# A change to a kernel

A Trainium2 kernel in raw Bass. Each change is traced through the code before it is run; then its result is given, and at the end why.

## The inputs

From the reference program:

~~~python
D_MODEL = 1024
BATCH = 1
SEQ = 1024
DEPTH = 2
GRID_W = 64
CTX_LEN = 256
CHUNK = 128
A_HEADS = 4
A_HEAD_DIM = 128
A_W = A_HEADS * A_HEAD_DIM
B_GROUPS = 4
B_GROUP_DIM = 128
B_W = B_GROUPS * B_GROUP_DIM
AB_IN = 3 * A_W + 2 * B_W
AB_OUT = A_W + B_W
C_HEADS = 16
C_KV_HEADS = 4
C_GROUP = C_HEADS // C_KV_HEADS
C_HEAD_DIM = 64
C_Q_W = C_HEADS * C_HEAD_DIM
C_KV_W = C_KV_HEADS * C_HEAD_DIM
C_IN = 2 * C_Q_W + 2 * C_KV_W
WINDOW = 128
Q_BLOCK = 128
ROPE_BASE = 10000.0
NORM_EPS = 1e-6
NEG_INF = -1e30
N_EVEN = (DEPTH + 1) // 2
N_ODD = DEPTH // 2
DEPTH_2 = 1
D_MIX = D_MODEL
ATTN_WIDTH = D_MIX // 2
HEAD_DIM = 64
N_HEADS = ATTN_WIDTH // HEAD_DIM
CONV_WIDTH = D_MIX - ATTN_WIDTH
CONV_GROUPS = CONV_WIDTH // HEAD_DIM
CONV_K = 31
D_IN = 3 * ATTN_WIDTH + N_HEADS + 2 * CONV_WIDTH
D_FF = int(math.ceil((8 * D_MODEL / 3) / 256) * 256)
N_MOD = 6
EPS = 1e-6
_drawn_inputs = setup_inputs
def setup_inputs(seed=0):
    out = dict(first_inputs(seed))
    for name, value in second_inputs(seed + 1).items():
        if name != "x":
            out[name + "_2"] = value
    return out
def setup_inputs(seed=0):
    import zlib
    import numpy as np
    out = dict(_drawn_inputs(seed))
    spreads = {}
    factors = {'ctx': 4.029,
     'norm_g': 7.674,
     'ada_b': 2.875,
     'v_norm_g': 8.0,
     'spatial_b': 8.0,
     'sink_logit': 8.0,
     'final_g': 2.745,
     'conv_b_2': 40.727,
     'conv_ln_g_2': 16.024,
     'conv_ln_b_2': 64.0,
     'mix_pre_g_2': 3.199,
     'mix_post_g_2': 10.475,
     'ffn_pre_g_2': 3.107,
     'ffn_post_g_2': 12.303,
     'ada_b_2': 3.614}
    for name, (base, spread) in spreads.items():
        noise = np.random.default_rng([zlib.crc32(name.encode()), seed]).standard_normal(out[name].shape)
        drawn = base * np.exp(spread * noise) if base else spread * noise
        out[name] = __import__('jax').numpy.asarray(drawn.astype(out[name].dtype))
    for name, factor in factors.items():
        out[name] = (out[name] * factor).astype(out[name].dtype)
    return out
~~~

## The kernel

This version passes the check below. Parts that the changes do not touch are left out, as marked.

~~~python
import math
from contextlib import ExitStack
import numpy as np
import concourse.bass as bass
from concourse import mybir
F32 = mybir.dt.float32
F32R = mybir.dt.float32r
ALU = mybir.AluOpType
ACT = mybir.ActivationFunctionType
AX = mybir.AxisListType
P = 128
D = 1024
KT = D // P
T = 1024
C = 256
HALF = 512
NB_T = T // P
EPS = 1e-6
NEG = -1e30
# ... lines 20 to 49 left out
def shape_tables():
# ... lines 51 to 55 left out
        both = np.concatenate([np.cos(ang) * s, -np.sin(ang) * s], axis=1)
# ... lines 57 to 60 left out
    both = np.concatenate([np.cos(ang) * s, -np.sin(ang) * s], axis=1)
# ... lines 62 to 71 left out
    left = np.where(m >= q, 0.0, -NEG)
# ... lines 73 to 81 left out
def plan():
# ... lines 83 to 87 left out
        tl.append(dict(kind=kind, name=name, layer=layer, group=group, part=part, ws=ws, kts=kts,
                       mid=mid, last=last, h=h, **kw))
# ... lines 90 to 92 left out
        tl.append(dict(kind=kind, name=name, **kw))
    def ada_beside(*vs):
        return [(v, k, x, slot("raw", ("ada", v, k, x), None)) for v in vs for k in range(KT) for x in range(2)]
    def adav(v, n, first=KT):
# ... lines 97 to 200 left out
    def ada_pool(v, half):
        tiles = [(v, k, x, slot("raw", ("ada", v, k, x), None)) for k in range(4 * half, 4 * half + 4) for x in range(2)]
# ... lines 203 to 319 left out
    def hidden(ch, p, w, last=True, **kw):
        lin(("fi", ch, p), "fi", ch, p, w, last=last, **kw)
    def hidden_out(ch, p, w, last=True, gs=(0, 1)):
# ... lines 323 to 340 left out
    def ada_half(half):
        tiles = [(11, k, x, slot("raw", ("ada", 11, k, x), None)) for k in range(4 * half, 4 * half + 4) for x in range(2)]
# ... lines 343 to 396 left out
def program(nc, a, marks, old):
    TL, SLOTS = plan()
    ctx = ExitStack()
    with ctx:
        slab = ctx.enter_context(nc.sbuf_tensor("slab", [P, 227328 // 4], F32))
        base = [None]
        def at(name, shape, dt, off):
            return nc.alloc_sbuf_tensor_at(name, [P] + shape, dt, offset=BASE + off)
        BASE = 1152
        HREG, WREG, XREG = 0, 81920, 122880
        MREG = 163840
        HXH, HXL = at("HXH", [KT, T], F32R, HREG), at("HXL", [KT, T], F32R, HREG + 32768)
        HCH, HCL = at("HCH", [KT, C], F32R, HREG + 65536), at("HCL", [KT, C], F32R, HREG + 73728)
# ... lines 410 to 420 left out
        def small(name, shape, dt=F32):
# ... lines 422 to 435 left out
        IDF, IDR, ONF = small("IDF", [P]), small("IDR", [P], F32R), small("ONF", [P])
        MOD = small("MOD", [12, 2, KT])
        MX, SU, RC = ([small(f"{n}{b}", [4]) for b in range(2)] for n in ("MX", "SU", "RC"))
# ... lines 439 to 445 left out
        EX = o[0]
# ... lines 447 to 469 left out
        KS, VS = at("KS", [4, T + C], F32R, XREG), at("VS", [10, 4, P], F32R, XREG + 20480)
# ... lines 471 to 474 left out
        PB = [at(f"PB{b}", [4, 642], F32, HREG + 16384 + 10272 * b) for b in range(2)]
        PTH, PTL = at("PTH", [5, HALF], F32R, HREG + 36928), at("PTL", [5, HALF], F32R, HREG + 47168)
# ... lines 477 to 482 stand in the diff
        CSUM, CRST = at("CSUM", [T], F32, M), at("CRST", [T], F32, M + 4096)
        CSQ = [at(f"CSQ{b}", [T], F32, M + 8192 + 4096 * b) for b in range(2)]
# ... lines 485 to 510 left out
        PS = ctx.enter_context(nc.psum_tensor("PS", [P, 8, HALF], F32))
# ... lines 512 to 524 left out
        def did(semaphore, *names, by=1):
            counts[semaphore.name] = counts.get(semaphore.name, 0) + by
            for n in names:
                marks[n] = (semaphore, counts[semaphore.name])
        def so_far(semaphore):
            return counts[semaphore.name]
        def upto(*name):
            return of(*name)[1]
        def of(*name):
            name = name[0] if len(name) == 1 else name
            if not old:
                return products_done, 1
            s, v = old[name]
            return semaphores[s.name], v
# ... lines 539 to 542 left out
        products_done, scalar_done = sem("products_done"), sem("scalar_done")
        vector_done, gpsimd_done = sem("vector_done"), sem("gpsimd_done")
# ... lines 545 to 561 left out
        rq_loaded, g_loaded, ot_stored, nb_loaded = (
            [sem(f"{n}{b}") for b in range(2)]
            for n in ("rq_loaded", "g_loaded", "ot_stored", "nb_loaded"))
        HOME = {e["name"]: e["home"] for e in TL if e.get("home")}
# ... lines 566 to 625 left out
        PV_LAG, OTT_AT, OTA_AT = {"c": 3, "f": 2}, {"c": 11, "f": 13}, {"c": 13, "f": 14}
        PT_RING = {"c": 5, "f": 8}
        def spread(which):
            steps = 32 if which == "c" else 16
            tiles = {}
            for z in range(steps):
                n = tcount(z + 1, which) - tcount(z, which)
                for x, u in enumerate(AT[which][n]):
                    tiles.setdefault(4 * z + u, []).append((z, x))
# ... lines 635 to 640 stand in the diff
            return max(TB[which][z, x] for x in range(tile_count(z, which)))
        def weights_of(z, i4):
            return (PB2E, PB2O)[z % 2][z // 2 % 2][i4]
        def step_at(u, at, steps):
            z = (u - at) // 4
            return z if (u - at) % 4 == 0 and 0 <= z < steps else None
# ... lines 647 to 686 left out
        cur, only = 0, None
# ... lines 688 to 728 left out
        def bank(name, b, n=HALF, p0=0, p1=P):
# ... lines 730 to 754 left out
        def x_rows(part, tb, n=1):
# ... lines 756 to 773 left out
        CO_STARTS = (131, 132)
# ... lines 775 to 779 left out
        def store_out(queue, part, tb, x, g=slice(0, 2)):
# ... lines 781 to 786 left out
        def _(sp):
            with nc.allow_non_contiguous_dma(reason="small parameters"):
                sp.dma_start(IDF[:, :], a["t_ident"]).then_inc(rows_loaded, 16)
# ... lines 790 to 824 left out
            def load_q(b):
                kv, hf = b // 2, b % 2
                if b < 2:
                    for j in range(4):
                        sp.wait_ge(q_stored[j], upto("qst", ("q", 1, "h1"), j))
                if b == 1:
                    sp.wait_ge(products_done, upto("job", ("g", 1, "h1")))
                if b >= 2:
                    sp.wait_ge(products_done, upto("sc", "c", 16 * (b - 1) - 1))
                for x in range(2):
                    for half in range(2):
                        src = QXD[x][64 * half:64 * half + 64, 2 * kv:2 * kv + 2, hf * HALF:(hf + 1) * HALF]
                        for o_ in (slice(0, 64), slice(64, P)):
                            sp.dma_start(QS[b % 2][x][o_, half:4:2, :].bitcast(F32), src).then_inc(rq_loaded[b % 2], 16)
                            did(rq_loaded[b % 2], ("rql", b), by=16)
# ... lines 840 to 846 stand in the diff
                    sp.wait_ge(vector_done, upto("XW", 1))
                    sp.wait_ge(products_done, upto("job", ("g", 1, "h1")))
                sp.dma_start(GT[b % 2][:, :, :],
                             GD[:, 2 * kv:2 * kv + 2, hf * HALF:(hf + 1) * HALF]).then_inc(g_loaded[b % 2], 16)
                did(g_loaded[b % 2], ("gl", b), by=16)
            def load_qk(hd):
# ... lines 853 to 861 left out
                for dst, src in ((QH2, QHD), (QL2, QLD), (KS2, None)):
                    for o_, kd in ((slice(0, 64), KHD), (slice(64, P), KLD)):
                        sp.dma_start(dst[b][o_, :].bitcast(F32), (kd if src is None else src)[own_, p_, :]).then_inc(qk_loaded[b], 16)
                        did(qk_loaded[b], ("qkl", hd), by=16)
            def load_nb(hd):
                if hd >= 2:
                    sp.wait_ge(vector_done, upto("mx", "f", 4 * (2 * (hd - 2) + 1) + 3))
# ... lines 869 to 898 left out
            def load_rows(n):
                if n == 1:
                    sp.wait_ge(products_done, upto("sc", "c", 111))
                else:
                    sp.wait_ge(vector_done, upto("mx", "f", 55))
                for pair in range(4 if n == 1 else 2):
                    if n == 1:
                        sp.wait_ge(ot_stored[0], upto("ost", "c", 2 * pair))
                    elif pair == 0:
                        sp.wait_ge(ot_stored[0], upto("ost", "f", 0))
                        sp.wait_ge(ot_stored[1], upto("ost", "f", 1))
                    else:
                        sp.wait_ge(ot_stored[0], upto("ost", "f", 2))
                        sp.wait_ge(ot_stored[1], upto("ost", "f", 3, 0))
# ... lines 913 to 934 stand in the diff
                if f == 8:
                    store_v()
# ... lines 937 to 944 left out
                    load_rows(2)
# ... lines 946 to 1010 left out
        def _(pool):
            g = nc.gpsimd
            def split(n):
                r, m = RPOS[n], HALF
                pool.wait_ge(raw_loaded[r], upto("raw", n))
                if SLOTS[n][1][:2] == ("b2", "f"):
# ... lines 1017 to 1019 left out
                    g.tensor_tensor(WFL[:, :], RAW[:, r, 0:8 * KT], WFH[:, :].bitcast(F32), ALU.subtract).then_inc(gpsimd_done, 1)
# ... lines 1021 to 1042 left out
                g.tensor_tensor(WL[:, sw, 0:m], raw_of(n)[:, 0:m], WH[:, sw, 0:m].bitcast(F32), ALU.subtract).then_inc(gpsimd_done, 1)
# ... lines 1044 to 1060 left out
            def ada_tile(v, k, x, n):
                acc, cond = ada_acc(v, None, x)[:, :], CS[:, k, 2:3] if v >= 6 else CS[:, k, 0:1]
                pool.wait_ge(raw_loaded[RPOS[n]], upto("raw", n))
                if k == 0:
                    g.tensor_scalar(acc, raw_of(n), cond, 0.0, ALU.mult, ALU.add).then_inc(gpsimd_done, 1)
                else:
                    pool.wait_ge(gpsimd_done, so_far(gpsimd_done))
                    tmp = ATMP[1 if v < 8 else 0 if v < 11 else 2][:, :]
                    g.tensor_scalar(tmp, raw_of(n), cond, 0.0, ALU.mult, ALU.add).then_inc(gpsimd_done, 1)
                    did(gpsimd_done, ("ada_product", v, k, x))
                    pool.wait_ge(gpsimd_done, upto("ada_product", v, k, x))
                    g.tensor_tensor(acc, tmp, acc, ALU.add).then_inc(gpsimd_done, 1)
                did(gpsimd_done, ("ada_acc", v, None, k, x), ("rawfree", n))
            def page_weights(e):
# ... lines 1075 to 1083 left out
                def low(pg, i):
# ... lines 1085 to 1088 left out
                    g.tensor_tensor(WL[:, unit_slot(u), :], src, WH[:, unit_slot(u), :].bitcast(F32), ALU.subtract).then_inc(gpsimd_done, 1)
# ... lines 1090 to 1115 left out
            for e in TL:
# ... lines 1117 to 1146 left out
                ahead = [x["ws"][-1] for x in TL[:TL.index(e)] if x.get("ws")]
# ... lines 1148 to 1153 left out
                left = list(e["ada"])
                if left:
                    done[0] = left[-1][-1] + 1
                if e["kind"] == "attc":
                    pool.wait_ge(products_done, upto("job", ("adac", 5, 1)))
                    pool.wait_ge(vector_done, upto("kr", ("q", 1, "h1"), 3))
                    pool.wait_ge(products_done, upto("job", ("g", 1, "h1")))
# ... lines 1161 to 1176 stand in the diff
                            n = (4 * (s % 2) + i4 + 1) * P
                            pool.wait_ge(vector_done, upto("rc", "f", 4 * s + i4))
                            x = weights_of(s, i4)[:, :]
                            g.tensor_scalar(x, x, RC[s % 2][:, i4:i4 + 1], 1.0, ALU.mult, ALU.mult).then_inc(gpsimd_done, 1)
                            did(gpsimd_done, ("P", "f", s, i4))
                            if left and i4 in (0, 3):
                                ada_tile(*left.pop(0))
            split_until(len(SLOTS))
        @block.tensor
        def _(pe):
            mm = nc.tensor.matmul
            def three(out, wh, wl, xh, xl, first, last, group=True):
                kw = {} if group else {"skip_group_check": True}
                mm(out, wh, xh, start=first, stop=False, **kw)
                mm(out, wh, xl, start=False, stop=False, **kw)
                return mm(out, wl, xh, start=False, stop=last, **kw)
            def stat(name, n, part):
# ... lines 1194 to 1198 left out
                mm(bank(name, 0, w), ONF[:, :], sum_of(n, part)[:, 0:w], start=True, stop=True).then_inc(products_done, 1)
                did(products_done, ("job", name))
                if n == 2:
# ... lines 1202 to 1204 left out
                    mm(bank(name, 1, w), EPSM[:, :], SUM2[part][:, 0:w], start=False, stop=True).then_inc(products_done, 1)
# ... lines 1206 to 1315 left out
            for e in TL:
# ... lines 1317 to 1477 left out
                elif kind == "dft":
                    for x, r in enumerate((e["odd"], e["odd"] + 2)):
                        for q in range(2):
                            for i in range(2):
# ... lines 1482 to 1485 left out
                                for cs in range(2):
                                    w_ = slice(cs * 256, cs * 256 + 256)
# ... lines 1488 to 1495 left out
                elif kind == "dftc":
                    pe.wait_ge(vector_done, upto("AB", 9))
                    hc = [x[:, :, :].rearrange("p k c -> p (k c)") for x in (HCH, HCL)]
                    for kt in range(2):
                        n = e["ws"][kt]
                        pe.wait_ge(gpsimd_done, upto("w", n))
                        for cs in range(2):
                            w_ = slice(cs * 256, cs * 256 + 256)
# ... lines 1504 to 1518 left out
                elif kind == "yrows":
                    ch, half = e["ch"], e["half"]
                    off = PARTS[part][0] + half * 256
                    for k in range(KT):
                        pe.wait_ge(vector_done, upto("yadd", ch - 1, k // 4, part))
                        for t2 in range(2):
                            mm(bank(name, 2 * t2 + k // 4)[:, (k % 4) * P:(k % 4 + 1) * P],
                               Y[:, k, off + t2 * P:off + (t2 + 1) * P], IDF[:, :], is_transpose=True, start=k % 4 == 0, stop=False, skip_group_check=True)
                    for t2 in range(2):
# ... lines 1528 to 1536 left out
                        did(products_done, ("rows", part, 2 * half + t2), ("job", name),
                            *[("used", n) for w_ in e["wout"] for n in w_ if half + t2 == 2])
                elif kind == "attc":
                    pe.wait_ge(*of("free", prev[name][0]))
                    pe.wait_ge(vector_done, upto("nsk"))
                    tiles = spread("c")
                    for u in range(max(tiles) + PV_LAG["c"] + 1):
                        s, h = u // 4, u % 4
                        if u == min(tiles):
                            pe.wait_ge(*of("free", prev[name][1]))
                        if s < 32:
                            kv, i = s // 8, s % 8
                            sb = 2 * (u % 2)
                            if u >= 2:
                                pe.wait_ge(vector_done, upto("mx", "c", u - 2))
                            pe.wait_ge(rq_loaded[(s // 4) % 2], upto("rql", s // 4))
                            q = slice((i % 4) * P, (i % 4 + 1) * P)
                            qh, ql = (QS[(s // 4) % 2][x][:, h, q] for x in range(2))
                            p0 = 1 if i in (0, 7) else 0
                            b0 = i - 1 if i > 0 else 0
                            nblk = 3 - p0
                            A_ = PS[:, sb, (1 + p0) * P:HALF]
                            kx = KS[:, kv, b0 * P:(b0 + nblk) * P]
                            mm(A_, qh, kx, start=True, stop=False, skip_group_check=True)
                            mm(A_, ql, kx, start=False, stop=True, skip_group_check=True)
                            B_ = PS[:, sb + 1, 0:256]
                            mm(B_, qh, KS[:, kv, T:T + C], start=True, stop=False)
                            ins = mm(B_, ql, KS[:, kv, T:T + C], start=False, stop=True)
                            hd = kv * 4 + h
                            if i == 0 or (h < 2 and i in (1, 7)):
                                sink = (PS[:, sb, p0 * P + 127:p0 * P + 128] if h < 2 else PS[:, sb + 1, 256:257])
# ... lines 1568 to 1600 stand in the diff
                    for u in range(max(tiles) + PV_LAG["f"] + 1):
                        s, i4 = u // 4, u % 4
                        if u == 6:
                            conv_sums(("cvar", "x"), 2)
                        if u == min(tiles) + PV_LAG["f"]:
                            pe.wait_ge(*of("free", prev[name][1]))
                        if s < 16:
# ... lines 1608 to 1613 left out
                            else:
                                pe.wait_ge(vector_done, upto("mx", "f", u - 2))
                            pe.wait_ge(qk_loaded[hd % 2], upto("qkl", hd))
                            q = slice(i * P, (i + 1) * P)
                            for b in range(G + 1):
                                w_ = min(n - b * HALF, HALF)
# ... lines 1620 to 1628 left out
                        for z, j in tiles.get(u - PV_LAG["f"], []):
                            tb, hd, G = TB["f"][z, j], z // 2, z % 2
                            c0 = max(0, j - 4 * G) * P
                            last = j == 4 * G + 3
# ... lines 1633 to 1636 left out
                            pe.wait_ge(vector_done, upto("ptl", "f", tb))
                            mm(PS[:, 6 + z % 2, c0:HALF], VS2[hd % 2][:, j, :], PT2H[:, tb % PT_RING["f"], c0:HALF],
                               start=j == 0, stop=False, skip_group_check=True)
                            mm(PS[:, 6 + z % 2, c0:HALF], VS2[hd % 2][:, j, :], PT2L[:, tb % PT_RING["f"], c0:HALF],
                               start=False, stop=last, skip_group_check=True).then_inc(products_done, 1)
                            did(products_done, ("pvt", "f", tb), *([("pv", "f", z)] if last else []))
                        for z, j in tiles.get(u, []):
                            tb = TB["f"][z, j]
                            if tb >= 2:
                                pe.wait_ge(vector_done, upto("ptl", "f", tb - 2))
# ... lines 1647 to 1652 left out
                        if u in WO_STARTS:
                            if u == 71:
                                pe.wait_ge(vector_done, upto("mx", "f", 63))
                            lin_step(next(x for x in TL if x["name"] == ("wo", 0, "h0")), *WO_STARTS[u])
        @block.scalar
        def _(act):
            A = nc.scalar.activation
            stg, outn = [0], []
            def high_q(name, j):
                act.wait_ge(vector_done, upto("kr", name, j))
                at_ = QLINS.index(name)
# ... lines 1664 to 1672 left out
                act.dma_start(QXD[x][:, group * 4 + j, off:off + w], SQ[x][j][:, :].bitcast(F32)).then_inc(q_stored[j], 16)
                did(q_stored[j], ("qst", name, j), by=16)
# ... lines 1675 to 1680 stand in the diff
                did(scalar_done, ("pth", "c", tb))
            def weights_high2(z, j):
                tb, c0 = TB["f"][z, j], max(0, j - 4 * (z % 2)) * P
                act.wait_ge(products_done, upto("tr", "f", tb))
                if tb >= PT_RING["f"]:
                    act.wait_ge(products_done, upto("pvt", "f", tb - PT_RING["f"]))
                A(PT2H[:, tb % PT_RING["f"], c0:HALF], PS[:, 4 + tb % 2, c0:HALF], ACT.Copy).then_inc(scalar_done, 1)
                did(scalar_done, ("pth", "f", tb))
            def pv_act(z):
                act.wait_ge(products_done, upto("pv", "c", z))
                if z:
                    act.wait_ge(vector_done, upto("ota", z - 1))
# ... lines 1693 to 1712 left out
            def conv_square(j):
                act.wait_ge(vector_done, upto("cc", j))
                if j >= 2:
                    act.wait_ge(vector_done, upto("csqr", 1))
# ... lines 1717 to 1723 stand in the diff
                did(ot_stored[b % 2], ("ost", "c", b), by=16)
            def store_low(name):
# ... lines 1726 to 1732 left out
            def split_home(group, off, j, lo):
                if group == "v2":
                    return VSD[off + j * P:off + (j + 1) * P, :, lo, :]
                return {"q2": (QHD, QLD), "k2": (KHD, KLD)}[group][lo][:, j, off:off + HALF]
# ... lines 1737 to 1749 left out
            for e in TL:
# ... lines 1751 to 1754 left out
                if kind == "params":
# ... lines 1756 to 1773 left out
                    A(IDR[:, :], IDF[:, :], ACT.Copy).then_inc(scalar_done, 1)
# ... lines 1775 to 1798 left out
                elif kind == "sum":
                    n = e["n"]
                    w = PARTS[part][1]
                    for i, k in enumerate(e.get("ks", range(KT))):
# ... lines 1803 to 1813 left out
                        first = name in HOME and k == 0
                        A(sum_of(n, part)[:, 0:w] if first else tm(name, i, w), src, ACT.Square).then_inc(scalar_done, 1)
# ... lines 1816 to 2146 left out
                elif kind in ("abfetch", "abload"):
# ... lines 2148 to 2165 left out
                    hh = HXH[:, n, :] if n < 8 else HCH[:, 4 * (n - 8):4 * (n - 7), :].rearrange("p k c -> p (k c)")
# ... lines 2167 to 2286 left out
                elif kind == "attc":
                    tiles = spread("c")
                    for u in range(4 * 31 + OTT_AT["c"] + 1):
# ... lines 2290 to 2297 left out
                        if s < 32:
                            i = s % 8
                            lo = (128 if i in (0, 7) else 0) + h // 2
                            x = PB[s % 2][:, h, lo:641 + h // 2]
                            act.wait_ge(vector_done, upto("mx", "c", u))
                            A(x, x, ACT.Exp, scale=-1.0, bias=MX[s % 2][:, h:h + 1],
                              accum_out=SU[s % 2][:, h:h + 1]).then_inc(scalar_done, 1)
# ... lines 2305 to 2310 left out
                elif kind == "attf":
                    tiles = spread("f")
                    for u in range(4 * 15 + OTT_AT["f"] + 1):
# ... lines 2314 to 2323 left out
                        if s < 16:
                            n = (4 * (s % 2) + i4 + 1) * P
                            x = weights_of(s, i4)[:, :]
                            act.wait_ge(vector_done, upto("mx", "f", u))
                            A(x, x, ACT.Exp, scale=-1.0, bias=MX[s % 2][:, i4:i4 + 1],
                              accum_out=SU[s % 2][:, i4:i4 + 1]).then_inc(scalar_done, 1)
# ... lines 2330 to 2355 left out
        def _(dve):
            v = nc.vector
            def rope(name, j, off, w, dst=None):
# ... lines 2359 to 2371 left out
                v.tensor_tensor(x if dst is None else dst, x, y, ALU.add).then_inc(vector_done, 1)
                did(vector_done, ("kr", name, j), ("tm", (name, 2 * j + 1)), *([("tm", (name, 2 * j))] if dst is not None else []))
            def low_q(name, j):
                dve.wait_ge(scalar_done, upto("sq", name, j, 0))
                v.tensor_tensor(SQ[1][j][:, :], RX[j][:, :], SQ[0][j][:, :].bitcast(F32), ALU.subtract).then_inc(vector_done, 1)
                did(vector_done, ("sq", name, j, 1))
            def pv_dve(z):
# ... lines 2379 to 2383 left out
                o_ = OT[b % 2][:, :, i * P:(i + 1) * P]
                v.tensor_tensor(o_[0:64], src[0:64, 0, :, :], OTT[0:64, :, :], ALU.add).then_inc(vector_done, 1)
# ... lines 2386 to 2393 stand in the diff
                    dve.wait_ge(g_loaded[b % 2], upto("gl", b))
                    v.tensor_tensor(OT[b % 2][:, :, :], OT[b % 2][:, :, :], GT[b % 2][:, :, :], ALU.mult).then_inc(vector_done, 1)
                    did(vector_done, ("og", b))
# ... lines 2397 to 2411 left out
            def low_rows(n, part, ks):
                b = 0 if part == "h0" else 1
                for k in ks:
                    if part == "h0" and n == 1:
                        dve.wait_ge(gpsimd_done, upto("ada_acc", 10, None, KT - 1, 1))
                        if k == 1:
                            dve.wait_ge(products_done, upto("pvt", "c", TB["c"][31, 1]))
                        if k > 1:
                            dve.wait_ge(products_done, upto("pv", "c", 31))
                    if part == "h0" and n == 2:
                        if k >= 4:
                            dve.wait_ge(products_done, upto("tr", "f", TB["f"][15, {7: 4, 6: 6, 5: 7, 4: 7}[k]]))
# ... lines 2424 to 2426 left out
                    v.tensor_tensor(hs(part, k, 1), rows_of(n, part, k), hs(part, k, 0).bitcast(F32), ALU.subtract).then_inc(vector_done, 1)
# ... lines 2428 to 2430 left out
            for e in TL:
# ... lines 2432 to 2450 left out
                elif kind == "small":
                    dve.wait_ge(scalar_done, upto("swh"))
                    dve.wait_ge(scalar_done, upto("smallh"))
                    v.tensor_tensor(SWL[:, :, :].rearrange("p h q -> p (h q)"), bank(name, 0),
                                        SWH[:, :, :].rearrange("p h q -> p (h q)").bitcast(F32), ALU.subtract).then_inc(vector_done, 1)
                    did(vector_done, ("free", name))
                    v.tensor_tensor(CHL[:, :], CHRAW[:, :], CHH[:, :].bitcast(F32), ALU.subtract).then_inc(vector_done, 1)
                    did(vector_done, "small_split")
                elif kind == "adav":
                    vv, n = e["v"], e["n"]
                    for k in e["ks"]:
                        for x in range(2):
                            w_ = e["ws"][k]
                            dve.wait_ge(raw_loaded[RPOS[w_]], upto("raw", w_))
# ... lines 2465 to 2533 left out
                elif kind in ("stat", "statpost"):
# ... lines 2535 to 2538 left out
                    v.reciprocal(rstd_of(n, part, w), r_[:, 0:w]).then_inc(vector_done, 1)
                    did(vector_done, ("rstd", n, part))
                    dve.wait_ge(vector_done, so_far(vector_done))
                elif kind == "apply":
# ... lines 2543 to 2552 left out
                    def lo(i):
                        k = ks[i]
                        dve.wait_ge(scalar_done, upto("hi", n, part, k))
                        v.scalar_tensor_tensor(hs(part, k, 1), tm(name, i, w), shift(n, part, k), hs(part, k, 0).bitcast(F32),
                                               ALU.add, ALU.subtract).then_inc(vector_done, 1)
# ... lines 2558 to 2761 left out
                elif kind == "abload":
                    n = e["a"]
                    hl = HXL[:, n, :] if n < 8 else HCL[:, 4 * (n - 8):4 * (n - 7), :].rearrange("p k c -> p (k c)")
                    hh = HXH[:, n, :] if n < 8 else HCH[:, 4 * (n - 8):4 * (n - 7), :].rearrange("p k c -> p (k c)")
# ... lines 2766 to 2833 left out
                elif kind == "pages":
# ... lines 2835 to 2845 left out
                    def hidden_low(pg, p):
# ... lines 2847 to 2850 left out
                        v.tensor_tensor(AHL[:, x, c0:c0 + HALF], tm(name, t), AHH[:, x, c0:c0 + HALF].bitcast(F32),
                                        ALU.subtract).then_inc(vector_done, 1)
# ... lines 2853 to 2900 left out
                elif kind == "yrows":
                    for t2 in range(2):
# ... lines 2903 to 2915 left out
                        v.reciprocal(r, r).then_inc(vector_done, 1)
# ... lines 2917 to 2986 left out
                elif kind == "flog":
                    FA, FB, FC = (x[0:8, :] for x in FL)
                    dve.wait_ge(scalar_done, upto("fln"))
                    v.tensor_tensor(FC, FC, FB, ALU.subtract).then_inc(vector_done, 1)
# ... lines 2991 to 2996 left out
                elif kind == "cmean":
                    dve.wait_ge(scalar_done, upto("cmu"))
                    for j in range(4):
                        v.tensor_tensor(CA[:, j, :], CA[:, j, :], CRST[:, :], ALU.subtract).then_inc(vector_done, 1)
# ... lines 3001 to 3012 left out
                elif kind == "attc":
                    dve.wait_ge(masks_loaded, upto("masksm"))
                    tiles = spread("c")
# ... lines 3016 to 3025 stand in the diff
                            low(z, ti)
                        z = step_at(u, OTA_AT["c"], 32)
                        if z is not None:
                            pv_dve(z)
                        if s < 32:
                            i = s % 8
                            lo, x = (128 if i in (0, 7) else 0), h // 2
                            mask = {0: MK0, 7: MK7}.get(i, MKM)
                            src = PS[:, 2 * (u % 2):2 * (u % 2) + 2, :].rearrange("p b n -> p (b n)")[:, 127 + lo + x:768 + x]
                            dve.wait_ge(products_done, upto("sc", "c", u))
                            if s >= 2:
                                dve.wait_ge(products_done, upto("tr", "c", last_tile(s - 2, "c")))
                            v.tensor_tensor_reduce(out=PB[s % 2][:, h, lo + x:641 + x], in0=src, in1=mask[:, x:641 - lo + x],
# ... lines 3039 to 3051 stand in the diff
                            low_rows(1, "h0", CO_LOW[u])
                elif kind == "attf":
                    tiles = spread("f")
                    def low2(z, j):
                        tb, c0 = TB["f"][z, j], max(0, j - 4 * (z % 2)) * P
                        w_ = tb % PT_RING["f"]
# ... lines 3058 to 3061 left out
                        dve.wait_ge(scalar_done, upto("pth", "f", tb))
                        v.tensor_tensor(PT2L[:, w_, c0:HALF], PS[:, 4 + tb % 2, c0:HALF],
                                        PT2H[:, w_, c0:HALF].bitcast(F32), ALU.subtract).then_inc(vector_done, 1)
                        did(vector_done, ("ptl", "f", tb))
                    for u in range(4 * 15 + OTA_AT["f"] + 1):
# ... lines 3067 to 3081 left out
                        if 1 <= u <= 64:
                            y, b, hh = u - 1, (u - 1) // 4 % 2, (u - 1) % 4
                            dve.wait_ge(scalar_done, upto("exp", "f", y))
                            if y >= 8:
                                dve.wait_ge(gpsimd_done, upto("P", "f", y // 4 - 2, hh))
                            v.reciprocal(RC[b][:, hh:hh + 1], SU[b][:, hh:hh + 1]).then_inc(vector_done, 1)
# ... lines 3088 to 3097 left out
                        if u in CONV_TAIL[0:4]:
                            x = CRST[:, CONV_TAIL.index(u) * 256:(CONV_TAIL.index(u) + 1) * 256]
                            v.reciprocal(x, x).then_inc(vector_done, 1)
# ... lines 3101 to 3128 left out
~~~

## The check

Each version is built for the chip and then run in the instruction-level simulator with its race detector on. The run must end, and the outputs must be finite and agree with the reference within bounds. A version can fail by a data race, a semaphore race, a deadlock, NaN or inf, wrong values, a read of memory that it has not written, or a refusal by the build. The simulator fills memory that was never written with NaN and refuses most reads of bytes that still belong to an earlier tile. The race detector takes semaphore waits and drains, with what follows from them, as order. Queue order serves between TensorE's matmuls and transposes, except in the row-tile case below; on another engine it does not order a compute instruction's write after an earlier compute instruction's read, whatever the distance. It also counts as data races, when nothing orders them, two engines on one PSUM bank and 32-partition quadrant, reads included; two matmuls from different row tiles of one tiling mode into one bank and quadrant; and two Pool instructions in which different Q7 cores both read or both write the same 16 partitions, the cores being counted from each operand's start partition. A wait on an engine's compute instruction covers its earlier compute instructions. Most reads of SBUF or PSUM bytes last written under another tensor's name are refused, padding included.

## Change 1, to the kernel above

~~~diff
--- before.py
+++ after.py
@@ -477,6 +477,8 @@
         OT = [at(f"OT{b}", [2, HALF], F32, M + 8192 + 4096 * b) for b in range(2)]
         GT = [at(f"GT{b}", [2, HALF], F32, M + 16384 + 4096 * b) for b in range(2)]
         OTT = at("OTT", [2, P], F32, M + 24576)
+        PTF = [at(f"PTF{b}", [HALF], F32, EX + 4096 + 2048 * b) for b in range(4)]
+        RCB = [at(f"RCB{b}", [4, 64], F32, EX + 12288 + 1024 * b) for b in range(2)]
         MKM, MK0, MK7 = at("MKM", [642], F32, M + 25600), at("MK0", [514], F32, M + 28192), at("MK7", [514], F32, M + 30272)
         SINK = at("SINK", [16], F32, M + 32352)
         U = at("U", [4, T + TAPS - 1], F32, M)
@@ -635,6 +637,19 @@
             return tiles
         TILES = {w: [x for u, xs in sorted(spread(w).items()) for x in xs] for w in "cf"}
         TB = {w: {x: n for n, x in enumerate(TILES[w])} for w in "cf"}
+        POOL_C = (0,)
+        C_LAG = {x: 4 if x[1] in POOL_C else PV_LAG["c"] for x in TILES["c"]}
+        SPREAD_C, PRODUCTS_C = spread("c"), {}
+        for u0, xs_ in sorted(SPREAD_C.items()):
+            for x in xs_:
+                PRODUCTS_C.setdefault(u0 + C_LAG[x], []).append(x)
+        FIRST_C, LAST_C = {}, {}
+        for u0 in sorted(PRODUCTS_C):
+            for x in PRODUCTS_C[u0]:
+                FIRST_C.setdefault(x[0], x)
+                LAST_C[x[0]] = x
+        ADA_AT = [u0 for u0 in range(4, 124) if u0 % 4 == 0 or (u0 % 4 == 3 and u0 // 4 % 5 < 3)][:48]
+        SCALE_AT, GATE_AT = 10, 15
         def tile_count(z, which):
             return tcount(z + 1, which) - tcount(z, which)
         def last_tile(z, which):
@@ -840,7 +855,7 @@
             def load_g(b):
                 kv, hf = b // 2, b % 2
                 if b >= 2:
-                    sp.wait_ge(vector_done, upto("og", b - 2))
+                    sp.wait_ge(*of("og", b - 2))
                 else:
                     for j in range(3):
                         sp.wait_ge(*of("tm", (("g", 1, "h1"), 1 + j)))
@@ -913,22 +928,27 @@
                     sp.dma_start(LR[0][:, 2 * pair:2 * pair + 2, :],
                                  OD[:, 2 * pair:2 * pair + 2, 0:HALF]).then_inc(rows_back[pair], 16)
                     did(rows_back[pair], ("lr", n, "h0", pair), by=16)
+            ATT_LOADS = {}
+            for b in range(2, 8):
+                c = next((x for x in range(4, 48) if ADA_AT[x - 4] >= 16 * b - 14), 48)
+                ATT_LOADS.setdefault(c, []).append(b)
             def beside(n):
                 c, f = n - first_ada(8), n - first_wo
                 if n == RSLOTS:
                     load_small()
                 if c == -8:
                     load_q(0)
-                if 0 <= c <= 48 and c % 8 == 0:
-                    if c // 8 < 6:
-                        load_g(c // 8)
-                    else:
-                        load_q(7)
-                        load_g(6)
-                        load_g(7)
-                        load_rows(1)
-                if 0 <= c < 48 and c % 8 == 4:
-                    load_q(c // 8 + 1)
+                if c == 0:
+                    load_g(0)
+                    load_g(1)
+                if c == 4:
+                    load_q(1)
+                for b in range(2, 8):
+                    if c in ATT_LOADS and b in ATT_LOADS[c]:
+                        load_g(b)
+                        load_q(b)
+                if c == 48:
+                    load_rows(1)
                 if f == 0:
                     load_qk(0)
                     load_nb(0)
@@ -1161,16 +1181,42 @@
                 else:
                     pool.wait_ge(cum_stored, upto("cumst"))
                 if e["kind"] == "attc":
-                    for s in range(32):
-                        i = s % 8
-                        lo = 129 if i in (0, 7) else 1
-                        for h in range(4):
-                            pool.wait_ge(vector_done, upto("rc", "c", 4 * s + h))
-                            x = PB[s % 2][:, h, lo:641]
-                            g.tensor_scalar(x, x, RC[s % 2][:, h:h + 1], 1.0, ALU.mult, ALU.mult).then_inc(gpsimd_done, 1)
-                            did(gpsimd_done, ("P", "c", s, h))
-                            if left and s + h and h in (3, 0):
-                                ada_tile(*left.pop(0))
+                    def split_tile(z, ti):
+                        tb = TB["c"][z, ti]
+                        w_ = tb % PT_RING["c"]
+                        pool.wait_ge(scalar_done, upto("ptf", z, ti))
+                        if tb >= PT_RING["c"]:
+                            pool.wait_ge(products_done, upto("pvt", "c", tb - PT_RING["c"]))
+                        g.tensor_scalar(PTH[:, w_, :], PTF[z % 4][:, :], 1.0, 0.0, ALU.mult, ALU.add).then_inc(gpsimd_done, 1)
+                        did(gpsimd_done, ("pth", "c", tb))
+                        pool.wait_ge(gpsimd_done, upto("pth", "c", tb))
+                        g.tensor_tensor(PTL[:, w_, :], PTF[z % 4][:, :], PTH[:, w_, :].bitcast(F32), ALU.subtract).then_inc(gpsimd_done, 1)
+                        did(gpsimd_done, ("ptl", "c", tb), ("ptf_free", z))
+                    def spread_reciprocals(z):
+                        pool.wait_ge(vector_done, upto("rc", "c", z))
+                        if z >= 2:
+                            pool.wait_ge(products_done, upto("rb", z - 2))
+                        g.tensor_scalar(RCB[z % 2][:, :, :], RC[z % 2][:, :].unsqueeze(2).broadcast_to([P, 4, 64]), 1.0, 1.0,
+                                        ALU.mult, ALU.mult).then_inc(gpsimd_done, 1)
+                        did(gpsimd_done, ("rcb", z))
+                    for u in range(4 * 31 + 9):
+                        z = step_at(u, 5, 32)
+                        if z is not None:
+                            spread_reciprocals(z)
+                        for z, ti in SPREAD_C.get(u - 1, []):
+                            if ti in POOL_C:
+                                split_tile(z, ti)
+                        z = step_at(u, GATE_AT, 32)
+                        if z is not None and z % 4 == 3:
+                            b = z // 4
+                            pool.wait_ge(vector_done, upto("ota", z))
+                            pool.wait_ge(vector_done, upto("gr", z))
+                            g.tensor_tensor(OT[b % 2][:, :, :], OT[b % 2][:, :, :], GT[b % 2][:, :, :], ALU.mult).then_inc(gpsimd_done, 1)
+                            did(gpsimd_done, ("og", b))
+                        if u in ADA_AT:
+                            if u >= 8:
+                                pool.wait_ge(vector_done, upto("mx", "c", u - 4))
+                            ada_tile(*left[ADA_AT.index(u)])
                 else:
                     for s in range(16):
                         for i4 in range(4):
@@ -1568,33 +1614,45 @@
                                 ins = mm(sink, ONF[0:1, :], NSK[0:1, hd:hd + 1], start=True, stop=True)
                             ins.then_inc(products_done, 1)
                             did(products_done, ("sc", "c", u))
-                        for z, ti in tiles.get(u - PV_LAG["c"], []):
+                        for z, ti in PRODUCTS_C.get(u, []):
                             tb, p_ = TB["c"][z, ti], key_blocks(z)[ti]
                             kv, i = z // 8, z % 8
                             blk = 8 + p_ - 3 if p_ >= 3 else (p_ - 1 if i == 0 else 5 + p_ if i == 7 else i - 1 + p_)
-                            last = ti == tile_count(z, "c") - 1
-                            if ti == 0 and z >= 2:
+                            first, last = FIRST_C[z] == (z, ti), LAST_C[z] == (z, ti)
+                            if first and z >= 2:
                                 pe.wait_ge(vector_done, upto("pvfree", "c", z - 2))
-                            pe.wait_ge(vector_done, upto("ptl", "c", tb))
-                            mm(PS[:, 6 + z % 2, :], VS[:, blk, kv, :], PTH[:, tb % PT_RING["c"], :], start=ti == 0, stop=False)
+                            pe.wait_ge(*of("ptl", "c", tb))
+                            mm(PS[:, 6 + z % 2, :], VS[:, blk, kv, :], PTH[:, tb % PT_RING["c"], :], start=first, stop=False)
                             mm(PS[:, 6 + z % 2, :], VS[:, blk, kv, :], PTL[:, tb % PT_RING["c"], :], start=False,
                                stop=last).then_inc(products_done, 1)
                             did(products_done, ("pvt", "c", tb), *([("pv", "c", z)] if last else []))
                         for z, ti in tiles.get(u, []):
                             tb, p_ = TB["c"][z, ti], key_blocks(z)[ti]
                             if tb >= 2:
-                                pe.wait_ge(vector_done, upto("ptl", "c", tb - 2))
+                                pe.wait_ge(*of("turned", "c", tb - 2))
                             for hh in range(4):
-                                pe.wait_ge(gpsimd_done, upto("P", "c", z, hh))
+                                pe.wait_ge(scalar_done, upto("exp", "c", 4 * z + hh))
                                 ins = nc.tensor.transpose(PS[:, 4 + tb % 2, hh * P:(hh + 1) * P],
                                                           PB[z % 2][:, hh, 1 + p_ * P:1 + (p_ + 1) * P], IDF[:, :])
                             ins.then_inc(products_done, 1)
                             did(products_done, ("tr", "c", tb))
+                        z = 31 if u == 130 else step_at(u, 8, 31)
+                        if z is not None:
+                            if z:
+                                pe.wait_ge(vector_done, upto("gr", z - 1))
+                            pe.wait_ge(gpsimd_done, upto("rcb", z))
+                            for r in range(2):
+                                ins = nc.tensor.transpose(PS[:, 2 * r + 1, 384:HALF],
+                                                          RCB[z % 2][:, 2 * r:2 * r + 2, :].rearrange("p h d -> p (h d)"), IDF[:, :])
+                            ins.then_inc(products_done, 1)
+                            did(products_done, ("rb", z))
                         if u in CO_STARTS:
                             if u == CO_STARTS[0]:
                                 pe.wait_ge(vector_done, upto("mx", "c", 127))
+                            else:
+                                pe.wait_ge(vector_done, upto("gr", 31))
                             lin_step(next(x for x in TL if x["name"] == ("co", 0, "h0")), 0,
-                                     (0, 1) if u == CO_STARTS[0] else (2, 3))
+                                     (0, 2) if u == CO_STARTS[0] else (1, 3))
                 elif kind == "attf":
                     pe.wait_ge(scalar_done, upto("masks2"))
                     tiles = spread("f")
@@ -1675,6 +1733,12 @@
             def weights_high(z, ti):
                 tb = TB["c"][z, ti]
                 act.wait_ge(products_done, upto("tr", "c", tb))
+                if ti in POOL_C:
+                    if z >= 4:
+                        act.wait_ge(gpsimd_done, upto("ptf_free", z - 4))
+                    A(PTF[z % 4][:, :], PS[:, 4 + tb % 2, :], ACT.Copy).then_inc(scalar_done, 1)
+                    did(scalar_done, ("ptf", z, ti), ("turned", "c", tb))
+                    return
                 if tb >= PT_RING["c"]:
                     act.wait_ge(products_done, upto("pvt", "c", tb - PT_RING["c"]))
                 A(PTH[:, tb % PT_RING["c"], :], PS[:, 4 + tb % 2, :], ACT.Copy).then_inc(scalar_done, 1)
@@ -1717,7 +1781,7 @@
                 A(CSQ[j % 2][:, :], CA[:, j, :], ACT.Square).then_inc(scalar_done, 1)
                 did(scalar_done, ("csq", j))
             def store_o(act, b):
-                act.wait_ge(vector_done, upto("og", b))
+                act.wait_ge(*of("og", b))
                 kv, hf = b // 2, b % 2
                 act.dma_start(OD[:, 2 * kv:2 * kv + 2, hf * HALF:(hf + 1) * HALF],
                               OT[b % 2][:, :, :]).then_inc(ot_stored[b % 2], 16)
@@ -2386,8 +2450,6 @@
                 did(vector_done, ("ota", z))
                 v.tensor_tensor(o_[64:P], src[64:P, 1, :, :], OTT[64:P, :, :], ALU.add).then_inc(vector_done, 1)
                 did(vector_done, ("ota", z), ("pvfree", "c", z), ("free", "attc"))
-                if i == 3 and b < 7:
-                    gated(b)
             def gated(b):
                 if True:
                     dve.wait_ge(vector_done, so_far(vector_done))
@@ -3016,10 +3078,12 @@
                     def low(z, ti):
                         tb = TB["c"][z, ti]
                         w_ = tb % PT_RING["c"]
+                        if ti in POOL_C:
+                            return
                         dve.wait_ge(scalar_done, upto("pth", "c", tb))
                         v.tensor_tensor(PTL[:, w_, :], PS[:, 4 + tb % 2, :], PTH[:, w_, :].bitcast(F32),
                                         ALU.subtract).then_inc(vector_done, 1)
-                        did(vector_done, ("ptl", "c", tb))
+                        did(vector_done, ("ptl", "c", tb), ("turned", "c", tb))
                     for u in range(4 * 31 + OTA_AT["c"] + 1):
                         s, h = u // 4, u % 4
                         for z, ti in tiles.get(u - 1, [])[:1]:
@@ -3039,13 +3103,21 @@
                                                    scale=1.0, scalar=3e38, op0=ALU.add, op1=ALU.min,
                                                    accum_out=MX[s % 2][:, h:h + 1]).then_inc(vector_done, 1)
                             did(vector_done, ("mx", "c", u))
-                        if 1 <= u <= 128:
-                            y, b, hh = u - 1, (u - 1) // 4 % 2, (u - 1) % 4
-                            dve.wait_ge(scalar_done, upto("exp", "c", y))
-                            if y >= 8:
-                                dve.wait_ge(gpsimd_done, upto("P", "c", y // 4 - 2, hh))
-                            v.reciprocal(RC[b][:, hh:hh + 1], SU[b][:, hh:hh + 1]).then_inc(vector_done, 1)
-                            did(vector_done, ("rc", "c", y))
+                        z = step_at(u, 5, 32)
+                        if z is not None:
+                            dve.wait_ge(scalar_done, upto("exp", "c", 4 * z + 3))
+                            if z >= 2:
+                                dve.wait_ge(gpsimd_done, upto("rcb", z - 2))
+                            v.reciprocal(RC[z % 2][:, :], SU[z % 2][:, :]).then_inc(vector_done, 1)
+                            did(vector_done, ("rc", "c", z))
+                        z = 31 if u == 131 else step_at(u, SCALE_AT, 31)
+                        if z is not None:
+                            b = z // 4
+                            dve.wait_ge(products_done, upto("rb", z))
+                            dve.wait_ge(g_loaded[b % 2], upto("gl", b))
+                            x = GT[b % 2][:, :, z % 4 * P:(z % 4 + 1) * P]
+                            v.tensor_tensor(x, PS[:, 1:4:2, 384:HALF], x, ALU.mult).then_inc(vector_done, 1)
+                            did(vector_done, ("gr", z))
                         for z, ti in tiles.get(u - 1, [])[1:]:
                             low(z, ti)
                         if u in CO_LOW:
~~~

### Trace

1. The hunks in order.
- New SBUF tensors `PTF[0..3]` ([512] fp32) and `RCB[0..1]` ([4, 64]) above `EX`.
- New tables `POOL_C`, `PRODUCTS_C`, `FIRST_C`, `LAST_C`, `ADA_AT`, and `SCALE_AT, GATE_AT = 10, 15`.
- `load_g` and `store_o` wait on `of("og", ...)`.
- `beside` issues `load_g(b)` and `load_q(b)` by `ATT_LOADS`.
- Pool loses the scaling of `PB`; it gains `split_tile`, `spread_reciprocals`, the `OT * GT` gate, and `ada_tile` at `ADA_AT`.
- TensorE: products follow `PRODUCTS_C`; weight transposes wait on `exp`; new transposes of `RCB` go to `PS[:, 1 or 3, 384:512]` (mark `rb`); `co` steps become (0, 2) and (1, 3).
- ScalarE copies tile 0 from bank 4 or 5 into `PTF`.
- VectorE: `gated(b)` leaves `pv_dve`; one reciprocal a step; a new multiply of `GT` by `PS[:, 1:4:2, 384:HALF]` (mark `gr`).

2. Space. `PTF` covers EX+4096 to EX+12288 and `RCB` EX+12288 to EX+14336, so they are disjoint. The value of `EX` and the other tensors placed there are left out. `PTF[z % 4]` is written by the ScalarE copy and read after `upto("ptf", z, ti)`; `RCB` is written by Pool and read after `upto("rcb", z)`.

3. Banks 1 and 3 are score banks. With `sb = 2 * (u % 2)`, even u writes banks 0 and 1, odd u banks 2 and 3, `B_ = PS[:, sb + 1, 0:256]`. The `mx` read takes flat columns `127 + lo + x:768 + x`, which ends at column 255 or 256 of bank 1 or 3, on all 128 partitions. Columns 384 to 511 are free as bytes, but the Trainium skill, "PSUM — Partial Sum Buffer", states that two engines on one bank and quadrant collide even at disjoint columns, and the check counts that as a race.

4. Does the `rb` write meet the `mx` read? For z = 0, `step_at(u, 8, 31)` fires at u = 8, at the end of TensorE's trip.
- Earlier in trip 8, TensorE waits `mx(6)`, writes scores into banks 0 and 1, and increments `sc(8)`.
- VectorE at u = 8 waits `sc(8)` and reads banks 0 and 1 for `mx(8)`. Its `mx(7)` reads banks 2 and 3.
- The transposes then write bank 1 (r = 0) and bank 3 (r = 1). Their own waits are `rcb(0)` and, from z = 1, `gr(z - 1)`.

`rcb(0)` follows `rc(0)`, issued by VectorE at u = 5 after `mx(5)`; it covers nothing later.

5. Does another wait of trip 8 reach `mx(7)` or `mx(8)`?
- The weight transposes wait `exp(4z + hh)` for all four heads. A tile of step 1 issued by u = 8 waits `exp(7)`, which follows `mx(7)`; that can order the bank 3 write after `mx(7)`. The offsets `AT` are left out, so this is open.
- For `mx(8)`, a tile of step 2 would be needed, and it waits `exp(11)`, which needs `sc(11)`, three trips later. It cannot be issued at u = 8.
- `turned(tb - 2)` and `ptl(tb)` come from `low`, which runs at VectorE trip u0 + 1 for a tile transposed at u0. For TensorE's trip 8 the tile `tb - 2` is from trip 7 at the latest, or earlier in trip 8. A first tile of trip 7 is lowered before `mx(8)` in VectorE's trip 8. A second tile of trip 7 is lowered after `mx(8)` by `tiles.get(u - 1, [])[1:]`; a wait on it would need `tb - 2` to be that tile, which means a second tile in trip 8 as well, or three tiles in trip 7. With about five tiles in four trips that is not the common pattern, though the table is left out.

No printed wait places the bank 1 transpose after `mx(8)`. In the other direction `mx(8)` waits `sc(8)` and `tr`, never `rb(0)`. TensorE's write and VectorE's read of bank 1 are therefore unordered on the printed lines.

6. Does the `gr` read meet the score matmuls? `gr(0)` is issued at VectorE u = 10, after `mx(10)`, and reads banks 1 and 3 after waiting `rb(0)`.
- TensorE trip 11 waits `mx(9)` and writes `B_` into bank 3. `mx(9)` precedes `gr(0)` in VectorE's stream, so the wait does not cover it.
- Can `gr(0)` be known to follow `sc(11)`? VectorE first waits `sc(11)` in its trip 11, after `gr(0)` is issued. Its other waits up to trip 10, among them `pth` for tiles of trip 9, `rb(0)` from trip 8, and `sc(10)`, all lie before TensorE's trip 11.
- TensorE trip 12 waits `mx(10)` and writes bank 1 at the head of the trip; `gr(0)` is waited on only at the end of that trip, by `upto("gr", z - 1)` before `rb(1)`.
- Waits in TensorE's trip 10 could include a VectorE mark from trip 10 only through a second tile of trip 9, lowered after `gr(0)`; that needs the same doubled tiles as in step 5, in every step.

So the bank 3 matmul at u = 11 and the bank 1 matmul at u = 12 are unordered against `gr(0)`.

7. Middle and last trips. z = 15: `rb` at u = 68 beside `mx(68)`, `gr` at u = 70 beside the scores of 71 and 72, the same pattern. z = 30: `rb` at u = 128, where s = 32 and no scores are written. z = 31: `rb` at 130, `gr` at 131; `co` (0, 2) at u = 131 avoids banks 1 and 3, and (1, 3) waits `gr(31)`. Only the tail is guarded.

8. Arithmetic. The transposed `RCB` slice is [128 queries, 2 heads x 64], giving head 2r on partitions 0 to 63 and head 2r + 1 on 64 to 127, which matches `o_[0:64]` and `o_[64:P]` over two r. The scale moves from `PB` into `GT`, so the product is unchanged. One PSUM input to the `gr` multiply is legal, and Pool touches only SBUF.

9. Reuse guards. `RC` is rewritten after `rcb(z - 2)`, `RCB` after `rb(z - 2)`, `PTF` after `ptf_free(z - 4)`, and `PTH` after `pvt(tb - 5)`. `GT` reloads after `og(b - 2)`, which follows `gr` of the block's last step.

10. Counts and deadlock. `ADA_AT` holds 30 multiples of 4 and 18 values with `u0 % 4 == 3`, 48 in all. The Pool loop runs u to 132; gates fire at u = 27, 43, ... 123 for b = 0 to 6, and b = 7 (u = 139) stays with the retained `gated`. `load_g(2)` sits at the first c with `ADA_AT[c - 4] >= 18`, that is c = 10, and waits `og(0)` at Pool u = 27. The Pool needs raw tiles only up to index 10 by then; the prefetch depth in the SP loop is left out, so no cycle is established.

11. Weighing. The conflicts on banks 1 and 3 (steps 5 and 6) lack an ordering wait in the printed code, recur in the steps from z = 0 up to the tail, and are reported from ordering alone, whatever the schedule. An overlap at `EX` or a queue cycle rests on unseen lines and ranks lower. The forecast is a data race, a PSUM bank conflict between TensorE and VectorE, met first near u = 8 to 11.

Verdict before the run: it fails with a data race (chance of passing: 7 in 100).

### Result

The version failed with a data race.

~~~text
PsumBankConflict: PSUM bank conflict (core 0): PE WRITE(PS) and the earlier DVE READ(PS) both use PSUM bank 1, partitions 0-31, and nothing orders them: the earlier instruction is DVE instruction #608 and engine PE is only synchronized with DVE instructions through #604.
Prior Instruction I-25556 : DVE TENSOR_TENSOR_REDUCE_ADD_MIN wait:S[products_done]>=318 out=[dt.float32@PB0_172_set:[[2568, 128], [1, 641]], dt.float32@MX0_98_set:[[4, 128], [1, 1]]] in=[dt.float32@PS_set+127:[[4096, 128], [1, 641]], dt.float32@MKM_187_set:[[642, 128], [1, 641]], 300000000000000000000000000000000000000, 1] isa_opcode=174 verify=True op_name=TENSOR_TENSOR_REDUCE_ADD_MIN rd1_en=True subdim=0 shape=CustomDveShape.TTSS imm2=0.0 row=1 perf_max=0 stateful=False 
Current Instruction I-9942 :  PE Matmult wait:S[gpsimd_done]>=423 out=[dt.float32@PS_set+896:[[4096, 128], [1, 128]]] in=[dt.float32@IDF_94_set:[[128, 128], [1, 128]], dt.float32@RCB0_185_set:[[256, 128], [1, 128]]] start_tensor_calc=True stop_tensor_calc=True is_transpose=True tile_size=(128, 128) tile_position=(0, 0) 
~~~

## Trying a fix

Step 5 found it: the `RCB` transpose writes `PS+896`, bank 1, while DVE #608, the `mx` read, is uncovered; PE knows DVE only through #604. The transposes need this trip's `mx`. Step 6's unordered `gr` read needs a wait before the next scores too.

~~~diff
--- before.py
+++ after.py
@@ -1596,4 +1596,7 @@
                             if u >= 2:
                                 pe.wait_ge(vector_done, upto("mx", "c", u - 2))
+                            z = step_at(u, SCALE_AT + 1, 31)
+                            if z is not None:
+                                pe.wait_ge(vector_done, upto("gr", z))
                             pe.wait_ge(rq_loaded[(s // 4) % 2], upto("rql", s // 4))
                             q = slice((i % 4) * P, (i % 4 + 1) * P)
@@ -1641,4 +1644,5 @@
                             if z:
                                 pe.wait_ge(vector_done, upto("gr", z - 1))
+                            pe.wait_ge(vector_done, upto("mx", "c", min(u, 127)))
                             pe.wait_ge(gpsimd_done, upto("rcb", z))
                             for r in range(2):
~~~

The `rb` transposes now follow both latest score reads, and the scores at u = 4z + 11 follow `gr(z)`. Scores of trips 9 and 10 keep columns 384 to 511. The waits name VectorE work that needs only TensorE work already issued, provided the left-out offsets end by 8. Remaining risks are that bound, the unseen place of `store_o` against the Pool gate, and the space above `EX`; they leave the outcome likely but open. Chance of passing: 76 in 100.

The patched version passed the check.

The run confirms that the patched version passes; it was not run on a chip. The patch cures the fault with real order. The added wait on `gr`, for step 6's conflict, was not tested alone. It orders more than the rule asks: TensorE now waits on `mx(u)` before both transposes, although bank 3 needs only `mx(u - 1)`. Each could instead stand after the `mx(u - 2)` wait of a trip that writes its bank. The bound of 8 was a guess at left-out offsets; with a larger one `mx(4z + 8)` and TensorE's trip 4z + 8 would wait on each other, so the run, which ended, bears it out.

## Why change 1 failed

The rule is in the check and in the Trainium skill, "PSUM — Partial Sum Buffer": two engines on one bank and quadrant collide even at disjoint columns, with an error status and wrong data. A run on the chip would go wrong where the two accesses overlap in time (not run). Before the change the scores of trip u waited on `mx(u - 2)`, the last read of their banks, and `mx(u)` waited on `sc(u)`.

The trace in hindsight. The forecast was right. Steps 4 and 5 decided it: no wait places the bank 1 transpose at u = 8 after `mx(8)`, which matches the message.

Step 5 is false where it says that `turned(tb - 2)` and `ptl(tb)` come from `low`: for tile 0 of each step `turned` is marked by the ScalarE copy into `PTF`, and `ptl` by Pool's `split_tile`. The message shows that no such wait covered the read it names.

Step 7's "Only the tail is guarded" is not shown for z = 30: `rb(30)` waits on `gr(29)`, which follows `mx(126)` but not `mx(127)`, a read of bank 3. The patch adds that wait through `min(u, 127)`. Step 10 overcounts: before the gate at u = 27 Pool has taken nine `ada_tile` entries, indices 0 to 8, not up to 10. Neither changes the verdict.

Steps 5 and 6 leaned on the left-out `AT` table; the message settles step 5 for bank 1. Bank 3 against `mx(7)` stays open. Step 6 weighs only the waits of TensorE's trip 10; for the bank 1 matmul at u = 12 those of trip 11 count too, and a second tile there could wait on the `low` of a trip 10 tile, which follows `gr(0)`, so that half is not shown. Step 6's second fault, `gr` against the score matmuls, was never reported by a run; the patched version adds the wait that rules it out. Steps 2 and 10 left `EX` and a queue cycle open; the pass, whose patch leaves the placement and the load order alone, shows neither in the simulator.

To carry over. When a change puts a new TensorE output into spare columns of a PSUM bank that another engine already reads on the same 32-partition quadrants in a rotating loop, list those readers trip by trip and find a wait that orders the write after the last read and before the next one. Do the same for the new reader against the bank's existing matmuls, since disjoint columns give no protection.
